# A change to a kernel

A Trainium2 kernel in raw Bass. Each change is traced through the code before it is run; then its result is given, and at the end why.

## The inputs

From the reference program:

~~~python
D_MODEL = 1024
BATCH = 1
SEQ = 256
DEPTH = 2
N_MIXERS = 2
D_PLE = 256
D_FF = 2816
RMS_EPS = 1e-6
SSD_EXPAND = 2
SSD_D_INNER = SSD_EXPAND * D_MODEL
SSD_HEAD_DIM = 64
SSD_HEADS = SSD_D_INNER // SSD_HEAD_DIM
SSD_GROUPS = 8
SSD_D_STATE = 128
SSD_CONV = 5
SSD_CHUNK = 128
SSD_BC = SSD_GROUPS * SSD_D_STATE
SSD_CONV_DIM = SSD_D_INNER + 4 * SSD_BC
SSD_IN_DIM = SSD_D_INNER + SSD_CONV_DIM + 2 * SSD_HEADS
GRID_W = 64
NA_HEAD_DIM = 64
NA_HEADS = D_MODEL // NA_HEAD_DIM
NA_WIN_ROWS = 8
NA_WIN_COLS = 16
NA_QBLOCK_COLS = 16
NA_KBLOCK_COLS = NA_QBLOCK_COLS + NA_WIN_COLS
NA_RPB_ROWS = 2 * NA_WIN_ROWS - 1
NA_RPB_COLS = 2 * NA_WIN_COLS - 1
N_SSD_LAYERS = (DEPTH + 1) // 2
N_NA_LAYERS = DEPTH // 2
DEPTH_2 = 1
HEAD_DIM = 64
N_HEADS_SB = 8
N_HEADS_FOX = 8
N_HEADS_MOBA = 8
BRANCH_WIDTH = 8 * HEAD_DIM
N_BRANCH = 3
D_FF_2 = 4 * D_MODEL
Q_BLOCK = 128
MOBA_BLOCK = 256
MOBA_TOPK = 3
MOBA_Q_CHUNK = 32
NEG_INF = -1e30
FORGET_BIAS_INIT = 2.0
def setup_inputs(seed=0):
    out = dict(first_inputs(seed))
    for name, value in second_inputs(seed + 1).items():
        if name != "x":
            out[name + "_2"] = value
    return out
def setup_inputs(seed=0):
    import zlib
    import numpy as np
    out = dict(_drawn_inputs(seed))
    spreads = {}
    factors = {'ffn1_norm': 4.668,
     'ffn2_norm': 7.13,
     'ple_norm': 27.648,
     'ple_post_norm': 21.557,
     'ssd_d': 7.285,
     'ssd_norm': 4.05,
     'na_q_norm': 24.889,
     'na_k_norm': 28.426,
     'na_rpb': 64.0,
     'norm_mix_2': 7.272,
     'norm_mlp_2': 17.704,
     'norm_final_2': 7.432,
     'b_forget_2': 2.8}
    for name, (base, spread) in spreads.items():
        noise = np.random.default_rng([zlib.crc32(name.encode()), seed]).standard_normal(out[name].shape)
        drawn = base * np.exp(spread * noise) if base else spread * noise
        out[name] = __import__('jax').numpy.asarray(drawn.astype(out[name].dtype))
    for name, factor in factors.items():
        out[name] = (out[name] * factor).astype(out[name].dtype)
    return out
~~~

## The kernel

This version passes the check below. Parts that the changes do not touch are left out, as marked.

~~~python
from contextlib import ExitStack
import numpy as np
import concourse.bass as bass
from concourse import mybir
F32 = mybir.dt.float32
F32R = mybir.dt.float32r
ALU = mybir.AluOpType
ACT = mybir.ActivationFunctionType
AX = mybir.AxisListType.X
P = 128
D = 1024
EPS = 1e-6
BIG = 1e30
# ... lines 14 to 19 stand in the diff
C_CM = C_REL + 384
C_NA = C_CM + 128
# ... lines 22 to 57 left out
GROUPS = {
    "t_sums": "cum cumT dtm fcum fgm", "t_scores": "nscore tscore", "t_turned": "npT tturn xT", "t_values": "values tval",
    "a_gates": "aexp dtabs dtexp dtln lnd ct fabs fexp fln", "a_exp": "nexp texp sexp", "a_turned": "pt s2",
    "a_softplus": "spabs spexp spln", "a_split": "oThi oShi mixhi m_hi pThi", "a_nonlinear": "relu ftmp sig psig",
# ... lines 62 to 68 stand in the diff
    def __init__(self, sems, known):
        self.sems, self.known = sems, known
        self.noted, self.count = {}, {}
    def sig(self, name, *key, by=1):
        sem = SEMAPHORE.get(name, name)
        self.count[sem] = self.count.get(sem, 0) + by
        self.noted[(name,) + key] = self.count[sem]
        return self.sems[sem], by
    def at(self, name, *key):
        return SEMAPHORE.get(name, name), self.known[(name,) + key] if self.known else 0
class Lane:
    def __init__(self, e, sems):
        self.e, self.sems, self.met, self.n, self.ready = e, sems, {}, 0, 0
    def wait_ge(self, name, value):
        if self.met.get(name, 0) < value:
            self.e.wait_ge(self.sems[name], value)
            self.met[name] = value
# ... lines 86 to 92 left out
        self.make, self.held = make, {}
# ... lines 94 to 97 left out
def f(x):
    return x.bitcast(F32)
def flat(x):
    return x.rearrange("p a b -> p (a b)")
def wsrc(w, k0, nk, c0, nc_):
# ... lines 103 to 112 stand in the diff
        for c in range(11):
            if extra is not None and c in (0, 2):
# ... lines 115 to 124 stand in the diff
                p.add(("pgate", i, c, k), [wsrc(dr["ple_w_gate"][i], 4 * k, 4, c * 512, 512)], 4, 512)
    ffn(0, dr["ffn1_w_gu"][0], dr["ffn1_w_down"][0])
    w = dr["ssd_w_in"][0]
    p.add(("dt",), [wsrc(w, 0, 8, 8192, 64)], 8, 64)
    for label in SSD_TILES:
# ... lines 130 to 165 left out
    for c in range(2):
        for y in range(8):
            p.add(("mdown", c, y), [wsrc(dr["w_down_2"][0], 4 * y, 4, c * 512, 512)], 4, 512)
    return p
SSD_TILES = [label for g in range(7) for label in (("z", g), ("x", g), ("bc", g, 0), ("bc", g, 1))]
# ... lines 171 to 176 stand in the diff
QUARTERS = ((0, 0), (0, 1), (1, 0), (1, 1))
QK_COL = (0, 1536, 3080)
GCOL = [PR_N, PR_N + 8, PR_N + 16, PR_N + 24, PR_N + 32, PR_N + 40, PR_N + 48, PR_N + 56, PR_MIX2, PR_MLP2]
def part(label, t, c, nco=2):
# ... lines 181 to 183 left out
        self.ids, self.i, self.held = ids, 0, set()
    def take(self):
        while True:
            b = self.ids[self.i % len(self.ids)]
            self.i += 1
            if b not in self.held:
                self.held.add(b)
                return b
# ... lines 192 to 198 left out
    for what, x in uses:
# ... lines 200 to 234 left out
    for what, m in three_steps():
# ... lines 236 to 253 left out
        elif what in ("logs", "sums"):
# ... lines 255 to 258 left out
def half(label, t):
    return (("w_rel",) if t else ("half",)) + label
# ... lines 261 to 271 left out
def programs(dr, mem, banks, plan, ev):
    sig, at = ev.sig, ev.at
# ... lines 274 to 278 left out
    U, LO, SU, SL, NLO = (cst[:, x:x + P] for x in (C_U, C_LO, C_SU, C_SL, C_NLO))
# ... lines 280 to 293 stand in the diff
    diag = mem["s1"][:, 0, 0:256]
# ... lines 295 to 309 left out
    def named(label):
        return ("w_rel",) + label
    def chunk(c):
        return slice(c * 512, (c + 1) * 512)
# ... lines 314 to 321 left out
    xTs, gate, bcs, yhl = mem["xTs"], mem["gate"], mem["bc"], mem["yhl"]
# ... lines 323 to 350 left out
    def itself(g, t):
        F0, B1, _, _ = weights(g)
# ... lines 353 to 355 left out
    def across(g, d):
        F0, B1, _, _ = weights(g)
# ... lines 358 to 362 left out
    def ends_of(x):
        ap = list(x.ap)
        return bass.AP(x.tensor, x.offset, [list(ap[0]), [256, 2], [1, P]])
    def sync(S):
        e = S.e
# ... lines 368 to 382 stand in the diff
                S.wait_ge(*at("y", 7))
            e.dma_start(mem["pT"][:, :, :], dr["pT"][i]).then_inc(*sig("d_pt", i, by=16))
# ... lines 385 to 391 stand in the diff
        def begin(n, i):
            ks = OPENING[n][i]
            k, z = ks[0], ks[-1] + 1
            slot = wview("raw", n)
            for c, src in enumerate(plan.tiles[n][0]):
                e.dma_start(slot[:, k:z, 256 * c:256 * c + 256], src[:, k:z, :]).then_inc(*sig(f"d_k{n}{i}", by=16))
        def residual(t, c):
            e.dma_start(h[:, t, chunk(c)], xsrc[:, t, chunk(c)]).then_inc(*sig(f"d_x{t}{c}", by=16))
# ... lines 400 to 402 left out
        residual(0, 1)
        residual(1, 1)
# ... lines 405 to 416 stand in the diff
        for t in range(2):
            for c in range(2):
                S.wait_ge(*at("out", t, c))
                e.dma_start(outd[:, t, chunk(c)], xn[:, t, chunk(c)]).then_inc(*sig("d_out", t, c, by=16))
        S.wait_ge(*at("d_out", 1, 1))
        e.nop()
    def tensor(T):
        empties = {}
        def mm(out, lhsT, rhs, start, stop, skip=False):
            return T.e.matmul(out, lhsT, rhs, start=start, stop=stop, skip_group_check=skip)
        def tr(out, in_):
            return T.e.transpose(out, in_, ident)
        def clear(*bs):
            for b in bs:
                if b in empties:
                    T.wait_ge(*at(*empties[b]))
        def take(*label):
            n = T.n
            T.n += 1
# ... lines 436 to 442 stand in the diff
                mm(out, hi[:, k, j:j + P], rhi[:, k, :], k == 0, False)
                mm(out, hi[:, k, j:j + P], rlo[:, k, :], False, False)
                last = mm(out, lo[:, k, j:j + P], rhi[:, k, :], False, k == nk - 1)
            return last
        def tokmajor(outs, hi, lo, xhi, xlo, k0, nk, first, final, xw=None):
            for k in range(nk):
                for t in range(2):
                    xh, xl = (x[:, k0 + k, t * P:(t + 1) * P] for x in (xhi, xlo))
# ... lines 451 to 460 left out
                    for o, z in cols:
                        last = mm(o, xl, hi[:, k, z], False, final and k == nk - 1)
            return last
        def turn(r, t, c):
            b = turn_bank(r, t, c)
            clear(b)
            T.wait_ge(*at("d_c"))
            T.wait_ge(*at("h", r, t, c) if r else at(f"d_x{t}{c}"))
            for i in range(4):
                turned = tr(banks[b][:, i * P:(i + 1) * P], h[:, t, c * 512 + i * P:c * 512 + (i + 1) * P])
            turned.then_inc(*sig("turn", r, t, c))
            empties[b] = ("hTlo", r, t, 4 * c + 3)
        def token_block(la, lb, bs, xhi, xlo, xw=None, between=None):
# ... lines 474 to 477 left out
        def token_half(x, label, bs, xhi, xlo, xw=None):
# ... lines 479 to 494 left out
        def first_block(r, la, lb, bs, late=True):
# ... lines 496 to 511 left out
        def opening_block(la, lb, bs):
# ... lines 513 to 518 left out
            for x, label in enumerate((la, lb)):
# ... lines 520 to 523 left out
                hi, lo = wview("whi", n), wview("wlo", n)
                for k in range(4):
# ... lines 526 to 528 left out
                    for t in range(2):
                        xh, xl = (y[:, 4 * x + k, t * P:(t + 1) * P] for y in (hThi, hTlo))
                        T.wait_ge(*at("hThi", 0, t, 4 * x + k))
                        T.wait_ge(*at("w_hi", n, k))
                        mm(banks[bs[t]], xh, hi[:, k, :], x + k == 0, False)
                        T.wait_ge(*at("hTlo", 0, t, 4 * x + k))
                        mm(banks[bs[t]], xl, hi[:, k, :], False, False)
                        T.wait_ge(*at("w_lo", n, k))
# ... lines 537 to 543 stand in the diff
                held.append((label, hi, lo, k0))
                k0 += hi.shape[1]
            for t in range(2):
                for i, (label, hi, lo, kk) in enumerate(held):
                    nk = hi.shape[1]
                    for k in range(nk):
                        xh, xl = (y[:, kk + k, t * P:(t + 1) * P] for y in (xhi, xlo))
# ... lines 551 to 558 stand in the diff
                        last.then_inc(*sig(*half(label, 0)))
        acc0 = [[banks[2 * t + c] for c in range(2)] for t in range(2)]
        def residual_in(r, c, bs):
            for t in range(2):
                empties[bs[t]] = ("h", r, t, c)
        def down(name, xhi, xlo, tiles, r, turn_last):
            for c in range(2):
                bs = ACC[c]
                clear(*bs)
                for y in range(tiles - 2):
                    label = name + (c, y)
                    hi, lo = take(*label)
                    tokmajor([[banks[b]] for b in bs], hi, lo, xhi, xlo, 4 * y, 4, y == 0, False).then_inc(*sig(*named(label)))
# ... lines 572 to 582 stand in the diff
            def turn_a(c):
                b = 4 + c % 2
                clear(b)
                for j in range(2):
                    for t in range(2):
                        T.wait_ge(*at("fa", i, c, t))
# ... lines 589 to 591 left out
            for c in range(11):
# ... lines 593 to 597 left out
                elif c == 0:
                    first_block(r, la, lb, pair(c), r != 2)
                else:
# ... lines 601 to 607 stand in the diff
                for t in range(2):
                    b = 4 + t
                    clear(b)
# ... lines 611 to 624 left out
        def ple_first(i, c, between=None):
            label = ("pproj", i, c)
            hi, lo = take(*label)
# ... lines 628 to 950 left out
                half_tile("qkv", 2, x, 0)
                half_tile("qkv", 2, x, 1)
            transposes(0, 0, (4, 5))
            half_tile("qkv", 4, 0, 0)
            half_tile("qkv", 4, 0, 1)
            half_tile("qkv", 4, 1, 0)
            transposes(1, 0, (6, 7))
            half_tile("qkv", 4, 1, 1)
            scores(0)
            half_tile("qkv", 1, 0, 0)
            half_tile("qkv", 1, 0, 1)
            scores(1)
            half_tile("qkv", 1, 1, 0)
            turn_p(0)
            half_tile("qkv", 1, 1, 1)
            values(0)
            scores(2)
            half_tile("qkv", 3, 0, 0)
            turn_p(1)
            half_tile("qkv", 3, 0, 1)
            values(1)
            scores(3)
            half_tile("qkv", 3, 1, 0)
            turn_p(2)
            turned(0)
            half_tile("qkv", 3, 1, 1)
            values(2)
            half_tile("qkv", 5, 0, 0)
            turn_p(3)
            half_tile("qkv", 5, 0, 1)
            values(3)
            half_tile("qkv", 5, 1, 0)
            turned(1)
            half_tile("qkv", 5, 1, 1)
# ... lines 985 to 1066 left out
            def sums():
                b = thbank["sums"]
                clear(b)
                T.wait_ge(*at("lsg"))
                mm(banks[b][:, 0:8], U, lsg[:, 0, :], True, True)
                mm(banks[b][:, 8:16], U, lsg[:, 1, :], True, False)
                mm(banks[b][:, 8:16], one.to_broadcast([P, P]), lsg[:, 0, :], False, True).then_inc(*sig("fcum"))
                empties[b] = ("cq",)
# ... lines 1075 to 1190 left out
    def scalar(A):
# ... lines 1192 to 1194 left out
        def copy(out, in_, **kw):
            return e.activation(out, in_, ACT.Identity, **kw)
        def ahead(m):
# ... lines 1198 to 1207 stand in the diff
            n = A.n
            A.n += 1
            if tile[label] != n:
                raise ValueError(label)
            ahead(n + NSPL - hold)
        def square(r, t, c):
            if r == 0:
                A.wait_ge(*at(f"d_x{t}{c}"))
            else:
                A.wait_ge(*at("h", r, t, c))
            if r == 2:
                A.wait_ge(*at("xnT", 1, 3))
            act(xn[:, t, chunk(c)], h[:, t, chunk(c)], ACT.Square, scale=1.0 / 32,
                accum_out=ss[:, 2 * t + c:2 * t + c + 1]).then_inc(*sig("sq", r, t, c))
        def high(r, t, c):
            A.wait_ge(*at("turn", r, t, c))
            A.wait_ge(*at("d_p"))
            for i in range(4):
                k = 4 * c + i
                copy(turned_into(r)[0][:, k, t * P:(t + 1) * P], banks[turn_bank(r, t, c)][:, i * P:(i + 1) * P],
                     scale=prm[:, GCOL[r] + k:GCOL[r] + k + 1]).then_inc(*sig("hThi", r, t, k))
        def early_quarters(r):
            high(r, 0, 0)
            high(r, 1, 0)
        def early_squares(r):
            square(r, 0, 0)
            square(r, 1, 0)
        def late_quarters(r):
            high(r, 0, 1)
            square(r, 0, 1)
            square(r, 1, 1)
            high(r, 1, 1)
# ... lines 1240 to 1268 stand in the diff
                    ple_after(extra, 1)
                take("up", i, c, 0)
# ... lines 1271 to 1275 left out
                for t in range(2):
                    A.wait_ge(*at(*half(("up", i, c, 1), t)))
                    A.wait_ge(*at("rs", r, t))
# ... lines 1279 to 1286 stand in the diff
                    A.wait_ge(*at("turn_m", c, t))
                    copy(mem["mThi"][:, 4 * c:4 * c + 4, t * P:(t + 1) * P], split4(banks[4 + t])).then_inc(*sig("mThi", c, t))
# ... lines 1289 to 1555 left out
        def three():
# ... lines 1557 to 1634 left out
            for br in range(3):
                for c in range(2):
# ... lines 1637 to 1641 left out
                    for q in (0, 1):
                        if br == 2:
                            m = 2 * c + q
                            A.wait_ge(*at("mixed", 2, m))
                            copy(flat(mem["mixhi"][:, 2 * m:2 * m + 2, :]), flat(mix[:, 2 * m:2 * m + 2, :])).then_inc(*sig("mixhi", m))
            for c, k in QUARTERS:
                take("out3", c, k)
                if c == 1 and k == 0:
                    early_quarters(9)
                    early_squares(9)
# ... lines 1652 to 1658 stand in the diff
        e.dma_start(h[:, 0, chunk(0)], xsrc[:, 0, chunk(0)]).then_inc(*sig("d_x00", by=16))
        e.dma_start(prm[:, :], dr["prm"]).then_inc(*sig("d_p", by=16))
        e.dma_start(h[:, 1, chunk(0)], xsrc[:, 1, chunk(0)]).then_inc(*sig("d_x10", by=16))
        def begin(n, i):
            for k in OPENING[n][i]:
                A.wait_ge(*at(f"d_k{n}{i}"))
                copy(wview("whi", n)[:, k, :], wview("raw", n)[:, k, :]).then_inc(*sig("w_hi", n, k))
# ... lines 1666 to 1694 left out
    def vector(V):
        e = V.e
        def tt(out, a, b, op):
            return e.tensor_tensor(out, a, b, op)
        def stt(out, a, s, b, op0, op1):
            return e.scalar_tensor_tensor(out, a, s, b, op0, op1)
        def ahead(m):
# ... lines 1702 to 1711 stand in the diff
            V.n += 1
            if tile[label] != n:
                raise ValueError(label)
            ahead(n + NSPL - hold)
        def mean_square(r, t):
            V.wait_ge(*at("sq", r, t, 1))
            e.tensor_scalar(ms[:, t:t + 1], ss[:, 2 * t:2 * t + 1], ss[:, 2 * t + 1:2 * t + 2], EPS, ALU.add, ALU.add).then_inc(*sig("ms", r, t))
        def low(r, t, c):
            V.wait_ge(*at("hThi", r, t, 4 * c + 3))
            for i in range(4):
                k = 4 * c + i
                hi, lo = (x[:, k, t * P:(t + 1) * P] for x in turned_into(r))
                stt(lo, banks[turn_bank(r, t, c)][:, i * P:(i + 1) * P], prm[:, GCOL[r] + k:GCOL[r] + k + 1], f(hi), ALU.mult, ALU.subtract).then_inc(*sig("hTlo", r, t, k))
        def early_quarters(r):
            low(r, 0, 0)
            low(r, 1, 0)
        def late_quarters(r):
            low(r, 0, 1)
            mean_square(r, 0)
            mean_square(r, 1)
            low(r, 1, 1)
        def residual(r, t, c, event, b, scalar):
            V.wait_ge(*at(*event))
            stt(h[:, t, chunk(c)], banks[b], scalar, h[:, t, chunk(c)], ALU.mult, ALU.add).then_inc(*sig("h", r, t, c))
        def scaled(t):
            V.wait_ge(*at("rs", 1, t))
            for c in range(2):
                e.tensor_scalar(xn[:, t, chunk(c)], h[:, t, chunk(c)], rstd(1, t), None, ALU.mult).then_inc(*sig("xn", 1, t, c))
        def down(name, tiles, r, scalars):
            for c in range(2):
                for y in range(tiles):
                    if c and y == 0:
                        for t in range(2):
                            residual(r, t, 0, half(name + (0, tiles - 1), t), ACC[0][t], scalars[t])
                    if c == 0 or y < tiles - 1:
# ... lines 1747 to 1775 stand in the diff
                    ple_after(extra, 1)
                take("up", i, c, 0)
# ... lines 1778 to 1782 left out
                for t in range(2):
                    V.wait_ge(*at("ftmp", i, c, t))
# ... lines 1785 to 1792 stand in the diff
                    V.wait_ge(*at("mThi", c, t))
                    dst = (slice(None), slice(4 * c, 4 * c + 4), slice(t * P, (t + 1) * P))
                    tt(mem["mTlo"][dst], split4(banks[4 + t]), f(mem["mThi"][dst]), ALU.subtract).then_inc(*sig("mTlo", c, t))
# ... lines 1796 to 2172 left out
                    e.tensor_copy(cq[:, :, :], split3(banks[thbank["sums"]][:, 0:16])).then_inc(*sig("cq"))
# ... lines 2174 to 2233 left out
        for t in range(2):
            V.wait_ge(*at("rs", 10, t))
            V.wait_ge(*at("d_row", 2))
            for c in range(2):
                stt(xn[:, t, chunk(c)], h[:, t, chunk(c)], rstd(10, t), mem["row"][:, chunk(c)], ALU.mult, ALU.mult).then_inc(*sig("out", t, c))
    def gpsimd(G):
# ... lines 2240 to 2254 stand in the diff
                G.wait_ge(*at("d_c"))
                tt(rstd(r, t), ms[:, t:t + 1], minus_half[:, t:t + 1], ALU.pow).then_inc(*sig("rs", r, t))
        def ple_rstd(i):
            for t in range(2):
                G.wait_ge(*at("pms", i, t))
                tt(st[:, 14 + t:15 + t], st[:, 12 + t:13 + t], minus_half[:, t:t + 1], ALU.pow).then_inc(*sig("prs", i, t))
# ... lines 2261 to 2270 left out
        def natt():
            def roots(i):
                c6 = NA_CHUNKS[i]
                which, c = c6 // 2, c6 % 2
                for t in range(2):
                    slot = 2 * which + t
# ... lines 2277 to 2301 left out
            bias(7)
# ... lines 2303 to 2325 stand in the diff
        rstds(9)
        rstds(10)
    return dict(S=sync, T=tensor, A=scalar, V=vector, G=gpsimd)
def layout(nc):
    at = [16512]
    mem = {}
    def put(name, shape, dt=F32, offset=None):
        size = int(np.prod(shape[1:])) * 4
        o = at[0] if offset is None else offset
        mem[name] = nc.alloc_sbuf_tensor_at(name, list(shape), dt, offset=o)
        if offset is None:
            at[0] += (size + 63) // 64 * 64
        return o + (size + 63) // 64 * 64
# ... lines 2339 to 2345 left out
    hT0 = at[0]
    put("hThi", [P, 8, 256], F32R)
    put("hTlo", [P, 8, 256], F32R)
    a0 = at[0]
# ... lines 2350 to 2354 left out
    def phase(*items):
# ... lines 2356 to 2359 left out
            raise ValueError(f"{items[-1][0]} ends at {o}")
# ... lines 2361 to 2366 stand in the diff
    put("fm", [P, 2, 512], F32, z + 72 * 1024)
    phase(("xTs", [P, 16, 256]), ("gate", [P, 16, 256]), ("bc", [P, 8, 4, 256]))
# ... lines 2369 to 2395 left out
    mem = layout(nc)
    with ExitStack() as ctx:
        banks = [ctx.enter_context(nc.psum_tensor(f"bank{i}", [P, 512], F32))[:, :] for i in range(8)]
        sems = Names(lambda name: ctx.enter_context(nc.semaphore("s_" + name)))
        plan = plan_of(dr)
# ... lines 2401 to 2409 left out
            engines["S"](Lane(e, sems))
        @block.scalar
        def _(e):
            engines["A"](Lane(e, sems))
        @block.vector
        def _(e):
            engines["V"](Lane(e, sems))
        @block.gpsimd
        def _(e):
            engines["G"](Lane(e, sems))
        @block.tensor
        def _(e):
            engines["T"](Lane(e, sems))
# ... lines 2423 to 2429 left out
def kernel(**inputs):
# ... lines 2431 to 2446 left out
    for name, v in arrays.items():
        ins["in_" + name] = v
        dr[name] = nc.dram_tensor("in_" + name, v.shape, F32, kind="ExternalInput").ap()
    dr["cum"] = nc.dram_tensor("cum", (4, 32, P), F32, kind="Internal").ap()
    dr["out"] = nc.dram_tensor("out_0", (1, 256, D), F32, kind="ExternalOutput").ap()
# ... lines 2452 to 2454 left out
~~~

## The check

Each version is built for the chip and then run in the instruction-level simulator with its race detector on. The run must end, and the outputs must be finite and agree with the reference within bounds. A version can fail by a data race, a semaphore race, a deadlock, NaN or inf, wrong values, a read of memory that it has not written, or a refusal by the build. The simulator fills memory that was never written with NaN and refuses most reads of bytes that still belong to an earlier tile.

## Change 1, to the kernel above

~~~diff
--- before.py
+++ after.py
@@ -14,6 +14,7 @@
 TOP = 3e38
 NRAW, NSPL = 4, 3
 TILE = 2048
+PAIRS = 7
 C_ID, C_HALF = 0, 128
 C_U, C_LO, C_SU, C_SL, C_NLO = (130 + 128 * i for i in range(5))
 C_REL = 770
@@ -62,7 +63,8 @@
     "v_gates": "fgT dtT zs dt dta dtadd dtpos nml later fgadd lsg cq yms qgain pms", "v_max": "nmax tmax", "v_recip": "nrec trec",
     "v_weights": "nnorm tfin", "v_logits": "tadd", "v_split": "oSlo oTlo mixlo m_lo pTlo", "v_qstat": "qss qms",
     "v_mix": "lifted mixed", "g_rstd": "rs prs qrs yrs", "t_products": "cbf cbb", "t_outputs": "y yrow", "v_weigh": "wmul wsum least",
-    "a_weigh": "exps", "v_outputs": "yev yg yTlo", "a_outputs": "yThi ysq",
+    "a_weigh": "exps", "v_outputs": "yev yg yTlo", "a_outputs": "yThi ysq", "g_differences": "dpair droot dsum",
+    "g_sums": "tfirst tsecond tsum", "g_merged": "h12 h22", "v_merged": "h11 um wm h21 h22p h12p",
 }
 SEMAPHORE = {name: group for group, names in GROUPS.items() for name in names.split()}
 class Events:
@@ -103,10 +105,14 @@
     return w[k0 * P:(k0 + nk) * P, c0:c0 + nc_].rearrange("(k p) c -> p k c", p=P)
 class Plan:
     def __init__(self):
-        self.tiles, self.index = [], {}
+        self.tiles, self.index, self.raws, self.raw_of = [], {}, [], {}
     def add(self, label, pieces, a, b):
-        self.index[label] = len(self.tiles)
+        n = len(self.tiles)
+        self.index[label] = n
         self.tiles.append((pieces, a, b))
+        if pieces:
+            self.raw_of[n] = len(self.raws)
+            self.raws.append(n)
 def plan_of(dr):
     p = Plan()
     def ffn(i, up, down, extra=None):
@@ -115,10 +121,18 @@
                 p.add(("pproj", extra, c // 2), [wsrc(dr["ple_w_proj"][extra], 0, 2, c * 256, 512)], 2, 512)
             for k in range(2):
                 p.add(("up", i, c, k), [wsrc(up, 4 * k, 4, x * 2816 + c * 256, 256) for x in range(2)], 4, 512)
-        for c in range(2):
-            for y in range(6):
-                nk = min(4, 22 - 4 * y)
-                p.add(("down", i, c, y), [wsrc(down, 4 * y, nk, c * 512, 512)], nk, 512)
+        def rest(c, y):
+            k0, nk = REST[c, y]
+            p.add(("down", i, c, y), [wsrc(down, k0, nk, c * 512, 512)], nk, 512)
+        rest(0, 0)
+        for j in range(PAIRS):
+            p.add(("paired", i, j), [wsrc(down, 2 * j, 2, 512, 512), wsrc(down, 2 * j, 2, 0, 512)], 2, 1024)
+            p.add(("mixed", i, j), None, 4, 512)
+            if j == 1:
+                rest(1, 0)
+        rest(0, 1)
+        rest(1, 1)
+        rest(1, 2)
     def ple(i):
         for c in range(2):
             for k in range(2):
@@ -171,6 +185,7 @@
 SSD_TILES += [("x", 7), ("bc", 7, 0), ("bc", 7, 1), ("z", 7)]
 OPENING = (((0,), (1,), (2, 3)), ((0, 1), (2, 3)))
 PREP = (8, 16, 24)
+REST = {(0, 0): (14, 4), (0, 1): (18, 4), (1, 0): (14, 2), (1, 1): (16, 4), (1, 2): (20, 2)}
 HALVES = 2 * len(PREP) + 2
 NA_CHUNKS = (0, 2, 4, 1, 3, 5)
 NA_OUT = ((0, 0), (1, 0), (0, 1), (1, 1))
@@ -280,14 +295,26 @@
     ss, ms, rs = st[:, 0:4], st[:, 4:6], st[:, 6:8]
     tile = plan.index
     nabank, thbank = na_banks(), three_banks()
-    pool_tiles = set()
     def wview(name, n):
         _, a, b = plan.tiles[n]
-        slots = NRAW if name == "raw" else NSPL
-        return mem[name][:, n % slots, 0:a * b].rearrange("p (a b) -> p a b", a=a)
-    def wflat(name, n, slots):
+        slot = plan.raw_of[n] % NRAW if name == "raw" else n % NSPL
+        return mem[name][:, slot, 0:a * b].rearrange("p (a b) -> p a b", a=a)
+    labels = list(plan.index)
+    def columns_of_tile(n):
         _, a, b = plan.tiles[n]
-        return mem[name][:, n % slots, 0:a * b]
+        return slice(512 if labels[n][0] == "paired" else 0, a * b)
+    def wsplit(name, n):
+        return mem[name][:, n % NSPL, columns_of_tile(n)]
+    def wsource(n):
+        if labels[n][0] == "mixed":
+            return mem[f"ts{labels[n][2] % 3}"][:, :]
+        return mem["raw"][:, plan.raw_of[n] % NRAW, columns_of_tile(n)]
+    def landed(n):
+        if labels[n][0] == "mixed":
+            return at("tsum", *labels[n][1:])
+        return at(f"d_w{plan.raw_of[n] % NRAW}", n)
+    def dTlo(c):
+        return mem["dTloA"][:, c, :, :] if c < 5 else mem["dTloB"][:, c - 5, :, :]
     def rstd(r, t):
         return st[:, 33 + 2 * (r % 2) + t:34 + 2 * (r % 2) + t]
     rsb = hwb[:, 0:256]
@@ -368,15 +395,18 @@
         xsrc = dr["x"].rearrange("a (t p) d -> p (a t) d", p=P)
         def load(n):
             pieces, a, b = plan.tiles[n]
-            slot = wflat("raw", n, NRAW).rearrange("p (a b) -> p a b", a=a)
-            if n >= NRAW:
-                last = (n - NRAW,) if n - NRAW > 1 else (n - NRAW, 3)
+            q, slot = plan.raw_of[n], wview("raw", n)
+            if q >= NRAW:
+                m = plan.raws[q - NRAW]
+                last = (m,) if m > 1 else (m, 3)
                 S.wait_ge(*at("w_hi", *last))
-                S.wait_ge(*at("w_lo" if n - NRAW not in pool_tiles else "w_lo_p", *last))
+                S.wait_ge(*at("w_lo", *last))
+                if labels[m][0] == "paired":
+                    S.wait_ge(*at("tsum", *labels[m][1:]))
             c = 0
             for src in pieces:
                 wd = src.shape[2]
-                e.dma_start(slot[:, :, c:c + wd], src).then_inc(*sig(f"d_w{n % NRAW}", n, by=16))
+                e.dma_start(slot[:, :, c:c + wd], src).then_inc(*sig(f"d_w{q % NRAW}", n, by=16))
                 c += wd
         def pos(i):
             if i == 0:
@@ -385,7 +415,7 @@
             e.dma_start(mem["row"][:, :], dr["ple_post_norm"][i:i + 1, :].partition_broadcast(P)).then_inc(*sig("d_row", i, by=16))
         def table():
             rp = dr["rpb"]
-            S.wait_ge(*at("h", 4, 1, 1))
+            S.wait_ge(*at("w_rel", "mixed", 2, PAIRS - 1))
             for y in range(2):
                 src = bass.AP(rp.tensor, 464 - 249 - 15 - (4 - y) * 31, [[1, 64], [465, 16], [1, 250]])
                 e.dma_start(mem["tb"][64 * y:64 * y + 64, :, 0:250], src).then_inc(*sig("d_tb", y, by=16))
@@ -405,12 +435,11 @@
         begin(1, 0)
         begin(1, 1)
         e.dma_start(cst[:, 130:NCST], dr["cst"][:, 130:NCST]).then_inc(*sig("d_c2", by=16))
-        for n in range(2, len(plan.tiles)):
+        for n in plan.raws[2:]:
             if n == tile["yout", 7] + 5:
                 pos(0)
-            if n == tile["up", 2, 0, 0] + 8:
+            if n == tile["qkv", NA_CHUNKS[1], 0]:
                 table()
-            if n == tile["down", 2, 0, 0]:
                 pos(1)
             load(n)
         outd = dr["out"].rearrange("a (t p) d -> p (a t) d", p=P)
@@ -436,7 +465,7 @@
             if tile[label] != n:
                 raise ValueError(label)
             T.wait_ge(*at("w_hi", n))
-            T.wait_ge(*at("w_lo_p" if n in pool_tiles else "w_lo", n))
+            T.wait_ge(*at("w_lo", n))
             return wview("whi", n), wview("wlo", n)
         def featmajor(out, hi, lo, j, rhi, rlo, nk=8):
             for k in range(nk):
@@ -537,7 +566,7 @@
                         last = mm(banks[bs[t]], xh, lo[:, k, :], False, 4 * x + k == 7)
                         if k == 3 and (t or x):
                             last.then_inc(*sig(*(half(label, t) if x else named(label))))
-        def closing_block(labels, bs, xhi, xlo, first, between=None):
+        def closing_block(labels, bs, xhi, xlo, first):
             held, k0 = [], first
             for label in labels:
                 hi, lo = take(*label)
@@ -551,8 +580,6 @@
                         mm(banks[bs[t]], xh, hi[:, k, :], kk + k == 0, False)
                         mm(banks[bs[t]], xh, lo[:, k, :], False, False)
                         last = mm(banks[bs[t]], xl, hi[:, k, :], False, kk + k + 1 == k0)
-                        if between and t and i == 0 and k == 1:
-                            between()
                     if t:
                         last.then_inc(*sig(*named(label)))
                     elif i == len(held) - 1:
@@ -572,11 +599,7 @@
                     if y == 0:
                         if c == 0:
                             turn_last()
-                        elif r < 10:
-                            turn(r, 0, 0)
-                            turn(r, 1, 0)
-                closing_block([name + (c, tiles - 2), name + (c, tiles - 1)], bs, xhi, xlo, 4 * (tiles - 2),
-                              (lambda: turn(1, 0, 1)) if c and r == 1 else None)
+                closing_block([name + (c, tiles - 2), name + (c, tiles - 1)], bs, xhi, xlo, 4 * (tiles - 2))
                 residual_in(r, c, bs)
         def ffn(i, r, extra=None):
             fa, aThi, aTlo = mem["fa"], mem["aThi"], mem["aTlo"]
@@ -601,7 +624,74 @@
                     token_block(la, lb, pair(c), hThi, hTlo, None, lambda: turn_a(c - 1))
                 for t in range(2):
                     empties[pair(c)[t]] = ("fa", i, c, t)
-            down(("down", i), aThi, aTlo, 6, r + 1, lambda: turn_a(10))
+            mixed_down(i, r + 1, lambda: turn_a(10))
+        def mixed_down(i, r, turn_last):
+            aThi, aTlo, dThi = mem["aThi"], mem["aTlo"], mem["dThi"]
+            tok = (slice(0, P), slice(P, 256))
+            def block_of(k, t):
+                return aThi[:, k, tok[t]], aTlo[:, k, tok[t]]
+            def difference(j, x):
+                return dThi[:, j, x, :], dTlo(j)[:, x, :]
+            def three_products(b, stationary, hi, lo, start, stop):
+                xh, xl = stationary
+                mm(banks[b], xh, hi, start, False)
+                mm(banks[b], xh, lo, False, False)
+                return mm(banks[b], xl, hi, False, stop)
+            def rest(c, y, bs, starts):
+                k0, nk = REST[c, y]
+                label = ("down", i, c, y)
+                hi, lo = take(*label)
+                T.wait_ge(*at("aTlo", i, (k0 + nk - 1) // 2))
+                for k in range(nk):
+                    for t in range(2):
+                        last = three_products(bs[t], block_of(k0 + k, t), hi[:, k, :], lo[:, k, :], starts[t] and k == 0, False)
+                last.then_inc(*sig(*named(label)))
+            def seven(j):
+                first, final = j == 0, j == PAIRS - 1
+                hi, lo = take("paired", i, j)
+                T.wait_ge(*at("aTlo", i, j))
+                T.wait_ge(*at("dTlo", i, j))
+                three_products(0, block_of(2 * j, 0), hi[:, 0, 512:1024], lo[:, 0, 512:1024], first, final)
+                three_products(2, difference(j, 2), hi[:, 1, 0:512], lo[:, 1, 0:512], first, False)
+                three_products(6, block_of(2 * j + 1, 0), hi[:, 1, 512:1024], lo[:, 1, 512:1024], False, False).then_inc(
+                    *sig("w_rel", "paired", i, j))
+                hi, lo = take("mixed", i, j)
+                if first:
+                    clear(4)
+                three_products(4, difference(j, 0), hi[:, 0, :], lo[:, 0, :], first, final)
+                three_products(5, block_of(2 * j, 1), hi[:, 1, :], lo[:, 1, :], first, final)
+                three_products(1, difference(j, 1), hi[:, 2, :], lo[:, 2, :], first, final)
+                three_products(7, block_of(2 * j + 1, 1), hi[:, 3, :], lo[:, 3, :], False, False).then_inc(*sig("w_rel", "mixed", i, j))
+            clear(6, 7)
+            rest(0, 0, (6, 7), (True, True))
+            turn_last()
+            clear(0, 1, 2, 3, 5)
+            for j in range(PAIRS):
+                seven(j)
+                if j == 1:
+                    rest(1, 0, (2, 3), (False, True))
+            for b, event in ((0, "um"), (1, "um"), (4, "h12p"), (5, "wm")):
+                empties[b] = (event, i)
+            closing_block([("down", i, 0, 1)], (6, 7), aThi, aTlo, REST[0, 1][0])
+            residual_in(r, 0, (6, 7))
+            held, k0 = [], REST[1, 1][0]
+            for y in (1, 2):
+                hi, lo = take("down", i, 1, y)
+                held += [(hi[:, k, :], lo[:, k, :], y) for k in range(REST[1, y][1])]
+            T.wait_ge(*at("aTlo", i, 10))
+            for t in range(2):
+                for k, (hi, lo, y) in enumerate(held):
+                    last = three_products(2 + t, block_of(k0 + k, t), hi, lo, False, k == len(held) - 1)
+                    if t == 0 and k == 2:
+                        turn(r, 0, 0)
+                    if t == 0 and k == 3:
+                        turn(r, 1, 0)
+                    if t and r == 1 and k == 1:
+                        turn(1, 0, 1)
+                    if t and k == REST[1, 1][1] - 1:
+                        last.then_inc(*sig(*named(("down", i, 1, 1))))
+                last.then_inc(*sig(*half(("down", i, 1, 2), t)))
+            residual_in(r, 1, (2, 3))
         def mlp():
             fa, aThi, aTlo = mem["fm"], mem["mThi"], mem["mTlo"]
             def turn_a(c):
@@ -1198,10 +1288,10 @@
             while A.ready < min(m, len(plan.tiles)):
                 n = A.ready
                 A.ready += 1
-                A.wait_ge(*at(f"d_w{n % NRAW}", n))
+                A.wait_ge(*landed(n))
                 if n >= NSPL:
-                    A.wait_ge(*at(*named(plan_labels[n - NSPL])))
-                copy(wflat("whi", n, NSPL), wflat("raw", n, NRAW)).then_inc(*sig("w_hi", n))
+                    A.wait_ge(*at(*named(labels[n - NSPL])))
+                copy(wsplit("whi", n), wsource(n)).then_inc(*sig("w_hi", n))
         split4 = lambda x: x.rearrange("p (a b) -> p a b", a=4)
         split2 = lambda x: x.rearrange("p (a b) -> p a b", a=2)
         def take(*label, hold=0):
@@ -1240,29 +1330,54 @@
         def down(name, tiles, r):
             for c in range(2):
                 for y in range(tiles):
-                    if r == 1 and c and y == tiles - 1:
-                        square(1, 0, 1)
-                        high(1, 0, 1)
                     take(*name, c, y)
                     if c and y == 1:
-                        if r != 10:
-                            early_quarters(r)
                         early_squares(r)
                     if c == 0 and y == 0:
                         yield
-            if r == 10:
-                square(r, 0, 1)
-                square(r, 1, 1)
-            elif r == 1:
-                square(1, 1, 1)
-                high(1, 1, 1)
-            else:
-                late_quarters(r)
+            square(r, 0, 1)
+            square(r, 1, 1)
         def ffn(i, r, extra=None):
             fa, aThi = mem["fa"], mem["aThi"]
             def high_a(c):
                 A.wait_ge(*at("turn_a", i, c))
-                copy(flat(aThi[:, 2 * c:2 * c + 2, :]), banks[4 + c % 2]).then_inc(*sig("aThi", i, c))
+                b = banks[4 + c % 2]
+                if c >= PAIRS:
+                    copy(flat(aThi[:, 2 * c:2 * c + 2, :]), b).then_inc(*sig("aThi", i, c))
+                    return
+                if c >= 2:
+                    A.wait_ge(*at("dsum", i, c - 2))
+                copy(mem["araw"][:, c % 2, :], b).then_inc(*sig("araw", i, c))
+                copy(aThi[:, 2 * c, 0:P], b[:, 0:P])
+                copy(aThi[:, 2 * c + 1, :], b[:, 256:512]).then_inc(*sig("aThi", i, c))
+            def high_d(c):
+                A.wait_ge(*at("dsum", i, c))
+                d = mem["dsum"][:, c % 2, :]
+                copy(aThi[:, 2 * c, P:256], d[:, 0:P])
+                copy(flat(mem["dThi"][:, c, :, :]), d[:, P:512]).then_inc(*sig("dThi", i, c))
+            def mixed_down(r):
+                take("down", i, 0, 0)
+                high_a(10)
+                for j in range(PAIRS):
+                    take("paired", i, j)
+                    take("mixed", i, j)
+                    if j == 1:
+                        take("down", i, 1, 0)
+                A.wait_ge(*at("w_rel", "paired", i, PAIRS - 1))
+                copy(flat(mem["ftmp"][:, :, :]), banks[0], scale=0.5).then_inc(*sig("root", i))
+                take("down", i, 0, 1)
+                take("down", i, 1, 1)
+                early_quarters(r)
+                early_squares(r)
+                if r == 1:
+                    square(1, 0, 1)
+                    high(1, 0, 1)
+                take("down", i, 1, 2)
+                if r == 1:
+                    square(1, 1, 1)
+                    high(1, 1, 1)
+                else:
+                    late_quarters(r)
             for c in range(11):
                 if extra is not None and c == 2:
                     take("pproj", extra, 1)
@@ -1279,8 +1394,9 @@
                     if c:
                         A.wait_ge(*at("fa", i, c - 1, t))
                     act(mem["ftmp"][:, t, :], bank_half(pair(c)[t], 0), ACT.Silu, scale=rstd(r, t)).then_inc(*sig("ftmp", i, c, t))
-            for _ in down(("down", i), 6, r + 1):
-                high_a(10)
+                if 1 <= c <= PAIRS:
+                    high_d(c - 1)
+            mixed_down(r + 1)
         def mlp():
             def high_a(c):
                 for t in range(2):
@@ -1652,7 +1768,6 @@
             late_quarters(9)
         def oT(i):
             return mem["oT"][:, i, :]
-        plan_labels = list(plan.index)
         e.preload_act_table_set("silu_and_others")
         e.dma_start(cst[:, 0:130], dr["cst"][:, 0:130]).then_inc(*sig("d_c", by=16))
         xsrc = dr["x"].rearrange("a (t p) d -> p (a t) d", p=P)
@@ -1702,10 +1817,8 @@
             while V.ready < min(m, len(plan.tiles)):
                 n = V.ready
                 V.ready += 1
-                if n in pool_tiles:
-                    continue
                 V.wait_ge(*at("w_hi", n))
-                tt(wflat("wlo", n, NSPL), wflat("raw", n, NRAW), f(wflat("whi", n, NSPL)), ALU.subtract).then_inc(*sig("w_lo", n))
+                tt(wsplit("wlo", n), wsource(n), f(wsplit("whi", n)), ALU.subtract).then_inc(*sig("w_lo", n))
         split4 = lambda x: x.rearrange("p (a b) -> p a b", a=4)
         def take(*label, hold=0):
             n = V.n
@@ -1747,29 +1860,67 @@
                         take(*name, c, y)
                     if c == 0 and y == 0:
                         yield
-                    if c and y == 1 and r != 10:
-                        early_quarters(r)
             for t in range(2):
                 residual(r, t, 1, half(name + (1, tiles - 1), t), ACC[1][t], scalars[t])
-                if r == 10:
-                    mean_square(10, t)
-                if r == 1 and t == 0:
-                    low(1, 0, 1)
-                    mean_square(1, 0)
-            if r == 1:
-                scaled(0)
+                mean_square(10, t)
             take(*name, 1, tiles - 1)
-            if r == 1:
-                mean_square(1, 1)
-                low(1, 1, 1)
-                scaled(1)
-            elif r != 10:
-                late_quarters(r)
         def ffn(i, r, extra=None):
             fa, aThi, aTlo = mem["fa"], mem["aThi"], mem["aTlo"]
             def low_a(c):
                 V.wait_ge(*at("aThi", i, c))
-                tt(flat(aTlo[:, 2 * c:2 * c + 2, :]), banks[4 + c % 2], f(flat(aThi[:, 2 * c:2 * c + 2, :])), ALU.subtract).then_inc(*sig("aTlo", i, c))
+                b = banks[4 + c % 2]
+                if c >= PAIRS:
+                    tt(flat(aTlo[:, 2 * c:2 * c + 2, :]), b, f(flat(aThi[:, 2 * c:2 * c + 2, :])), ALU.subtract).then_inc(*sig("aTlo", i, c))
+                    return
+                tt(aTlo[:, 2 * c, 0:P], b[:, 0:P], f(aThi[:, 2 * c, 0:P]), ALU.subtract)
+                tt(aTlo[:, 2 * c + 1, :], b[:, 256:512], f(aThi[:, 2 * c + 1, :]), ALU.subtract).then_inc(*sig("aTlo", i, c))
+            def low_d(c):
+                V.wait_ge(*at("dThi", i, c))
+                d = mem["dsum"][:, c % 2, :]
+                tt(aTlo[:, 2 * c, P:256], d[:, 0:P], f(aThi[:, 2 * c, P:256]), ALU.subtract)
+                tt(flat(dTlo(c)), d[:, P:512], f(flat(mem["dThi"][:, c, :, :])), ALU.subtract).then_inc(*sig("dTlo", i, c))
+            def merged():
+                um, wm = flat(mem["ftmp"][:, :, :]), flat(fa[:, :, :])
+                V.wait_ge(*at("root", i))
+                stt(h[:, 0, chunk(0)], banks[0], 0.5, h[:, 0, chunk(0)], ALU.mult, ALU.add).then_inc(*sig("h11", i))
+                V.wait_ge(*at("w_rel", "mixed", i, PAIRS - 1))
+                stt(um, banks[1], 0.5, um, ALU.mult, ALU.subtract).then_inc(*sig("um", i))
+                stt(h[:, 0, chunk(1)], banks[4], 0.5, h[:, 0, chunk(1)], ALU.mult, ALU.add).then_inc(*sig("h12p", i))
+                V.wait_ge(*at("um", i))
+                stt(wm, banks[5], 0.5, um, ALU.mult, ALU.add).then_inc(*sig("wm", i))
+                stt(h[:, 1, chunk(1)], banks[4], 0.5, h[:, 1, chunk(1)], ALU.mult, ALU.add).then_inc(*sig("h22p", i))
+                V.wait_ge(*at("wm", i))
+                tt(h[:, 1, chunk(0)], h[:, 1, chunk(0)], wm, ALU.subtract).then_inc(*sig("h21", i))
+            def mixed_down(r):
+                take("down", i, 0, 0)
+                low_a(10)
+                for j in range(PAIRS):
+                    take("paired", i, j)
+                    take("mixed", i, j)
+                    if j == 1:
+                        take("down", i, 1, 0)
+                merged()
+                take("down", i, 0, 1)
+                V.wait_ge(*at("h21", i))
+                for t in range(2):
+                    residual(r, t, 0, half(("down", i, 0, 1), t), 6 + t, 0.5)
+                take("down", i, 1, 1)
+                early_quarters(r)
+                V.wait_ge(*at("h22", i))
+                for t in range(2):
+                    residual(r, t, 1, half(("down", i, 1, 2), t), 2 + t, 0.5)
+                    if r == 1 and t == 0:
+                        low(1, 0, 1)
+                        mean_square(1, 0)
+                if r == 1:
+                    scaled(0)
+                take("down", i, 1, 2)
+                if r == 1:
+                    mean_square(1, 1)
+                    low(1, 1, 1)
+                    scaled(1)
+                else:
+                    late_quarters(r)
             for c in range(11):
                 if extra is not None and c == 2:
                     take("pproj", extra, 1)
@@ -1785,8 +1936,9 @@
                     if c:
                         V.wait_ge(*at("turn_a", i, c - 1))
                     stt(fa[:, t, :], bank_half(pair(c)[t], 1), rstd(r, t), mem["ftmp"][:, t, :], ALU.mult, ALU.mult).then_inc(*sig("fa", i, c, t))
-            for _ in down(("down", i), 6, r + 1, (0.5, 0.5)):
-                low_a(10)
+                if 1 <= c <= PAIRS:
+                    low_d(c - 1)
+            mixed_down(r + 1)
         def mlp():
             def low_a(c):
                 for t in range(2):
@@ -2240,15 +2392,6 @@
         e = G.e
         def tt(out, a, b, op):
             return e.tensor_tensor(out, a, b, op)
-        def ahead(m):
-            while G.ready < min(m, len(plan.tiles)):
-                n = G.ready
-                G.ready += 1
-                if n in pool_tiles:
-                    G.wait_ge(*at("w_hi", n))
-                    tt(wflat("wlo", n, NSPL), wflat("raw", n, NRAW), f(wflat("whi", n, NSPL)), ALU.subtract).then_inc(*sig("w_lo_p", n))
-        def take(*label):
-            ahead(tile[label] + NSPL)
         def rstds(r):
             for t in range(2):
                 G.wait_ge(*at("ms", r, t))
@@ -2303,23 +2446,64 @@
             roots(4)
         def three():
             for what, n in three_steps():
-                if what == "gate" and n % 2 == 0:
-                    take("gate", n // 2)
-                elif what == "keep" and n in (3, 7):
+                if what == "keep" and n in (3, 7):
                     br = n // 4
                     G.wait_ge(*at("oShi", br))
                     tt(flat(mem["oS"][:, 2 * br + 1, :, :]), flat(mem["oT"][:, br * 4:br * 4 + 4, :]), f(flat(mem["oS"][:, 2 * br, :, :])),
                        ALU.subtract).then_inc(*sig("oSlo_p", br))
+        def differences(i, c):
+            a, d = mem["araw"][:, c % 2, :], mem["dsum"][:, c % 2, :]
+            pairs = lambda x: x.rearrange("p (x c) -> p x c", x=2)
+            outer = bass.AP(a.tensor, a.offset, [list(list(a.ap)[0]), [384, 2], [1, P]])
+            G.wait_ge(*at("araw", i, c))
+            if c >= 2:
+                G.wait_ge(*at("dTlo", i, c - 2))
+            tt(pairs(d[:, 0:256]), a[:, P:256].unsqueeze(1).to_broadcast([P, 2, P]), outer, ALU.subtract).then_inc(*sig("dpair", i, c))
+            G.wait_ge(*at("dpair", i, c))
+            tt(d[:, 256:384], a[:, 384:512], d[:, 0:P], ALU.subtract).then_inc(*sig("droot", i, c))
+            G.wait_ge(*at("droot", i, c))
+            tt(d[:, 384:512], a[:, 256:384], d[:, 256:384], ALU.subtract).then_inc(*sig("dsum", i, c))
+        def sums(i, j):
+            n = tile["paired", i, j]
+            w, o = mem["raw"][:, plan.raw_of[n] % NRAW, :], mem[f"ts{j % 3}"][:, :]
+            halves = lambda x: x.rearrange("p (x c) -> p x c", x=2)
+            G.wait_ge(*landed(n))
+            if j >= 3:
+                G.wait_ge(*at("w_lo", tile["mixed", i, j - 3]))
+            elif j:
+                G.wait_ge(*at("w_rel", "up", i, 10, 1))
+            else:
+                G.wait_ge(*at("dTlo", i, PAIRS - 1))
+            tt(halves(o[:, 0:1024]), halves(w[:, 512:1536]), w[:, 0:512].unsqueeze(1).to_broadcast([P, 2, 512]), ALU.add).then_inc(*sig("tfirst", i, j))
+            G.wait_ge(*at("tfirst", i, j))
+            tt(o[:, 1024:1536], o[:, 0:512], w[:, 1024:1536], ALU.add).then_inc(*sig("tsecond", i, j))
+            G.wait_ge(*at("tsecond", i, j))
+            tt(o[:, 1536:2048], o[:, 1024:1536], w[:, 1536:2048], ALU.add).then_inc(*sig("tsum", i, j))
+        def ffn(i, extra=None):
+            for c in range(PAIRS):
+                differences(i, c)
+                if c == 2 and extra is not None:
+                    ple_rstd(extra)
+            for j in range(PAIRS):
+                sums(i, j)
+            G.wait_ge(*at("h12p", i))
+            tt(h[:, 0, chunk(1)], h[:, 0, chunk(1)], flat(mem["ftmp"][:, :, :]), ALU.add).then_inc(*sig("h12", i))
+            G.wait_ge(*at("wm", i))
+            G.wait_ge(*at("h22p", i))
+            tt(h[:, 1, chunk(1)], h[:, 1, chunk(1)], flat(mem["fa"][:, :, :]), ALU.add).then_inc(*sig("h22", i))
         rstds(0)
+        ffn(0)
         rstds(1)
         ssd()
         rstds(2)
-        ple_rstd(0)
-        for r in (3, 4, 5):
-            rstds(r)
+        ffn(1, 0)
+        rstds(3)
+        rstds(4)
+        ffn(2)
+        rstds(5)
         natt()
         rstds(6)
-        ple_rstd(1)
+        ffn(3, 1)
         rstds(7)
         rstds(8)
         three()
@@ -2361,6 +2545,14 @@
         return o
     phase(("aThi", [P, 22, 256], F32R), ("aTlo", [P, 22, 256], F32R), ("ftmp", [P, 2, 256]), ("fa", [P, 2, 256]), ("pp", [P, 2, D]),
           ("sg", [P, 2, D]), ("xn", [P, 2, D]), ("pT", [P, 2, 256]), ("pThi", [P, 2, 256], F32R), ("pTlo", [P, 2, 256], F32R))
+    put("araw", [P, 2, 512], F32, z + 64 * 1024)
+    put("dsum", [P, 2, 512], F32, z + 68 * 1024)
+    put("ts0", [P, TILE], F32, z + 64 * 1024)
+    put("ts1", [P, TILE], F32, hT0)
+    put("ts2", [P, TILE], F32, hT0 + 8 * 1024)
+    put("dThi", [P, PAIRS, 3, P], F32R, a0)
+    put("dTloA", [P, 5, 3, P], F32R, z + 56 * 1024)
+    put("dTloB", [P, PAIRS - 5, 3, P], F32R, z + 72 * 1024)
     put("rThi", [P, 8, 256], F32R, z + 48 * 1024)
     put("rTlo", [P, 8, 256], F32R, z + 56 * 1024)
     phase(("mThi", [P, 32, 256], F32R), ("mTlo", [P, 32, 256], F32R))
~~~

### Trace

**Step 1: the hunks in order.**
- Constants: `PAIRS = 7`, `REST`; groups `g_differences`, `g_sums`, `g_merged`, `v_merged`.
- `Plan`: `raws`/`raw_of`; `mixed` tiles have no DMA. Down tiles become `rest`, `paired`, `mixed`.
- Helpers: `wview`, `wsplit`, `wsource`, `landed`, `dTlo`; `wflat` and `pool_tiles` go.
- Sync: slots by raw index, extra `tsum` wait, `table()` and `pos(1)` later.
- Tensor: `closing_block` and `down` lose callbacks; `mixed_down` uses all eight banks.
- Scalar and Vector: partial `high_a`/`low_a`, new `high_d`/`low_d`, `root`, `merged`; `down` keeps only r = 10.
- GpSimd: tile splitting goes; `differences`, `sums`, two adds on `h` come.
- Layout: `araw`, `dsum`, `ts0..2`, `dThi`, `dTloA`, `dTloB` over old bytes.

**Step 2: activations.** A turned bank holds A11 | A21 | A12 | A22 at columns 0, 128, 256, 384. `outer` steps 384, so `d[:,0:256]` is A21−A11 and A21−A22. Then d2 = A22−A21+A11 and d3 = A12−A22+A21−A11. `copy(aThi[:, 2 * c, P:256], d[:, 0:P])` makes `block_of(2j,1)` equal A21−A11; the other three fill `dThi`.

**Step 3: weights.** Paired raw is B12 | B11 | B22 | B21, since the c = 512 piece lands first. `sums` gives B11+B12, B22+B12, B11+B12+B22, and that plus B21. `wsplit` starts at 512, and the products read only `hi[:,0,512:1024]` and `hi[:,1,:]`, so no unsplit column is read.

**Step 4: recombination.** Banks:
- b0 = A11·B11
- b6 += A12·B21
- b2 = d3·B22
- b4 = (A21−A22)(B11+B12)
- b5 = (A21−A11)(B22+B12)
- b1 = d2(B11+B12+B22)
- b7 += A22·(all)

C11 = b0+b6. C12 = b1−b0+b4+b2: the A22 and A21 terms cancel, leaving A11B12+A12B22. wm = b5+b1−b0 = A22(B11+B12+B22)−A21B11. C22 = wm+b4 = A21B12+A22B22, and C21 = b7−wm = A22B21+A21B11. The 0.5 factor is on every term. Signs agree.

**Step 5: K coverage and flags.** Pairs cover k 0..13. Column 0 rests cover 14..17 and 18..21; column 1 rests cover 14..15, 16..19 and 20..21. Banks 6 and 7 start in `rest(0,0)`. Bank 2 starts at j = 0, and bank 3 at `rest(1,0)` with `(False, True)`. `closing_block` with first = 18 never starts and stops at 22. Each bank has one start before its adds, which fits the Trainium skill's PSUM rule for accumulation groups.

**Step 6: is bank 4 released too early?** `empties[4]` is `("h12p", i)`, yet `h22p` reads bank 4 two instructions later. The first later use of banks 0, 1, 4 or 5 can only be `turn(r, 0, 0)`, which also waits `h(r,0,0)`. Vector issues that residual after `V.wait_ge(*at("h21", i))`, count 6 of `v_merged`, beyond `h22p` at 5. The weak event is covered by that second wait. Bank 0's Scalar reader is covered by Vector's wait on `root`.

**Step 7: difference buffers.** c = 0: `araw` slot 0 is written, Vector splits, GpSimd forms `dsum` slot 0. c = 2 reuses slot 0 only after `dsum(0)`, and GpSimd waits `dTlo(0)` before rewriting `dsum`. c = 6 is last; c ≥ 7 takes the plain branch. Each GpSimd read-after-write has its own wait (`dpair`, `droot`), as that engine's page demands.

**Step 8: sum buffers.** `ts0` lies over `araw`/`dsum`; `sums(0)` waits `dTlo(i, 6)`, the last reader. `ts1`/`ts2` are exactly `hThi`/`hTlo`, and j = 1, 2 wait for release of `("up", i, 10, 1)`, their last matmul. j = 3 and j = 6 reuse `ts0` after `w_lo` of mixed 0 and 3, which also implies `w_hi`. The next `high` and `square` follow `h(r,0,0)`, which Vector produces after splitting every mixed tile.

**Step 9: raw slots.** A paired slot has a third reader on GpSimd; `load` waits `tsum` for m paired. A mixed tile takes no slot, and `landed` returns `tsum` for it. Both pieces increment one slot semaphore, and the noted value is the second's.

**Step 10: deadlock over three split slots.** The order is d00, p0, m0, p1, m1, d10, p2. Taking d00 splits m0, needing up(10,1) released and `tsum(0)`, neither dependent on d00. Taking p0 splits p1 after d00's release; `rest(0, 0)` needs only `aTlo` 8. Bank 4 at m0 needs `aTlo(10)`, given right after Vector takes d00. At the end, taking d01 splits d12; taking d11 splits the next tile after d01's release. For r = 1 Tensor at t = 1, k = 1 waits `h(1,0,1)`, whose half signal came after t = 0. d11 is released at t = 1, k = 3, after which Scalar can take d12. The chain moves.

**Step 11: the merge.** `um` overwrites `ftmp` after `root`; Scalar's `root` write follows a release that lies after Tensor's wait on `fa(10)`. `wm` overwrites `fa` after the last mixed release, past the turn of tile 10. GpSimd's adds wait `h12p` (3, beyond `um` at 2), and `wm` with `h22p`. Vector's second-column residuals wait `h22`, which covers `h12`. Every PSUM operand is on Vector or Scalar, one per instruction.

**Step 12: overlays.** With the phase based at z, `dTloA` is 7680 bytes in `sg` (z+56K), `dTloB` 3072 bytes over `pT` and part of `pThi`. `low_d(5)` runs at c = 6, after the pproj tile at c = 2. `pos(1)` now follows `table()`, which waits the mixed release (2, 6), so `pT` lands after `dTloB` is read. `rTlo` shares `dTloA`'s bytes, but the ffn's matmuls read `hThi`/`hTlo`. What `ple_after` writes during c = 0..2, what else lies at `a0`, and `turn_bank` are left out. If `ple_after` used `xn` as scratch, it could meet `araw`.

**Step 13: GpSimd order.** `ple_rstd(extra)` comes after `differences(2)`. A wait on `prs` inside the c = 2 body would lock up; the printed part shows none, and the consumer is left out. Removing GpSimd's `ahead` drops nothing, because `pool_tiles` was empty. In the mlp, r = 10 keeps its squares and mean squares.

**Step 14: forecast.** No printed line yields a fault. The riskiest new access is the late read of bank 4 by `h22p`, closed by `turn`'s wait on `h(r,0,0)` behind Vector's `h21` wait. The remaining risk is the unseen ple scratch and the bytes at `a0`. A pass is expected.

Verdict before the run: it passes the check (chance of passing: 77 in 100).

### Result

The version passed the check. It also gave the right result on a Trainium2 chip.

## Why change 1 passed

A near version failed with a data race:

~~~text
PsumBankConflict: PSUM bank conflict (core 0): DVE READ(bank0) and the earlier Activation READ(bank0) both use PSUM bank 0, partitions 0-31, and nothing orders them: the earlier instruction is Activation instruction #135 and engine DVE is only synchronized with Activation instructions through #134.
Prior Instruction I-1420 : ACT Activation out=[dt.float32@ftmp_64_set:[[512, 128], [1, 512]]] in=[dt.float32@bank0_set:[[512, 128], [1, 512]], 0, 0.5, 0] func=ActivationFunctionType.Identity  update:S[s_root]++1
[cut]
~~~

From that version to this one:

~~~diff
--- before.py
+++ after.py
@@ -1882,8 +1882,7 @@
             def merged():
                 um, wm = flat(mem["ftmp"][:, :, :]), flat(fa[:, :, :])
-                V.wait_ge(*at("w_rel", "paired", i, PAIRS - 1))
+                V.wait_ge(*at("root", i))
                 stt(h[:, 0, chunk(0)], banks[0], 0.5, h[:, 0, chunk(0)], ALU.mult, ALU.add).then_inc(*sig("h11", i))
                 V.wait_ge(*at("w_rel", "mixed", i, PAIRS - 1))
-                V.wait_ge(*at("root", i))
                 stt(um, banks[1], 0.5, um, ALU.mult, ALU.subtract).then_inc(*sig("um", i))
                 stt(h[:, 0, chunk(1)], banks[4], 0.5, h[:, 0, chunk(1)], ALU.mult, ALU.add).then_inc(*sig("h12p", i))
~~~

Seven products leave bank 0 with two readers on different engines: Scalar's `copy(flat(mem["ftmp"][:, :, :]), banks[0], scale=0.5)`, which signals `root`, and Vector's `h11` instruction, `stt(h[:, 0, chunk(0)], banks[0], 0.5, ...)`. Both only read the bank, so no data dependence asks for an order. The PSUM page and the message ask for one: two engines in one bank and quadrant at once conflict, reads against reads included.

Here Vector runs `V.wait_ge(*at("root", i))` before `h11`, and Scalar issues its copy after the last paired release, so the two reads follow one another.

The near version waited only for `w_rel` of the last paired tile before `h11`, and took `root` later, before `um`. Both engines were then freed by the same Tensor release. The message names that pair: DVE READ(bank0) against the Activation instruction I-1420, which writes `ftmp_64_set` with scale 0.5 and updates `s_root`, DVE being synchronized only through Activation #134 while the copy is #135. The later wait protected `um`'s read of `ftmp`, not the bank. Moving it up serves both, and it replaces the paired wait, since `root` follows that release.

Banks 1, 4 and 5 have only Vector as a reader in the merge.

The trace in hindsight. The forecast was right, but the deciding risk was only brushed. Step 6 says "Bank 0's Scalar reader is covered by Vector's wait on `root`", which is the right line, but used for the bank's release to Tensor. No step asks whether Scalar and Vector may read bank 0 together. Step 14 ranks the `h22p` read of bank 4 as riskiest, while the near run broke at bank 0.

Step 7, "as that engine's page demands", is false: the page demands a wait when a different core wrote the partitions; these operands all start at partition 0, so each core reads its own.

Steps 6, 12 and 13 rest partly on left-out lines (`turn_bank`, `ple_after`, the bytes at `a0`, the consumer of `prs`). The pass settles these for the simulator; the chip run gave the right result.

To carry over. When a change gives one PSUM bank readers on two engines, check that a wait orders the two reads themselves, since a shared wait on the matmul's release leaves them free to collide.
